# A change to a kernel

A Trainium2 kernel in Tile. Each change is traced through the code before it is run; then its result is given, and at the end why.

## The inputs

From the reference program:

~~~python
D_MODEL = 1024
BATCH = 1
SEQ = 512
DEPTH = 2
GRID_W = 64
CTX_LEN = 256
EPS = 1e-6
D_LRU = D_MODEL // 4
LRU_HEADS = 4
LRU_HEAD_DIM = D_LRU // LRU_HEADS
CONV_W = 4
LRU_C = 8.0
MLA_V = 64
MLA_NOPE = 64
MLA_ROPE = 32
MLA_QK = MLA_NOPE + MLA_ROPE
D_MLA = D_MODEL // 2
MLA_HEADS = D_MLA // MLA_V
Q_RANK = 3 * D_MODEL // 8
KV_RANK = D_MODEL // 4
ROPE_FREQS = MLA_ROPE // 4
ROPE_BASE = 10000.0
D_POOL = D_MODEL // 4
POOL_WINDOWS = (2, 4, 8, 16)
POOL_GROUPS = len(POOL_WINDOWS)
POOL_GROUP_DIM = D_POOL // POOL_GROUPS
D_MIX = D_LRU + D_MLA + D_POOL
IN_SPLITS = (D_LRU, 2 * D_LRU, 2 * D_LRU + Q_RANK, 2 * D_LRU + Q_RANK + KV_RANK,
             2 * D_LRU + Q_RANK + KV_RANK + MLA_ROPE)
D_IN = IN_SPLITS[-1] + D_POOL
D_FF = 4 * D_MODEL
Q_BLOCK = 128
kernel_name = "hybrid_rglru_mla_pool_diffusion_block"
F32 = jnp.float32
~~~

The reference program's inputs, by name, type and shape:

~~~text
x: float32 [1, 512, 1024]
c: float32 [1, 1024]
ctx: float32 [1, 256, 1024]
c_ctx: float32 [1024]
w_mod: float32 [2, 1024, 6144]
b_mod: float32 [2, 6144]
g_norm1: float32 [2, 1024]
g_norm2: float32 [2, 1024]
w_in: float32 [2, 1024, 1440]
conv_w: float32 [2, 4, 256]
conv_b: float32 [2, 256]
lru_w_a: float32 [2, 2, 4, 64, 64]
lru_b_a: float32 [2, 2, 256]
lru_w_x: float32 [2, 2, 4, 64, 64]
lru_b_x: float32 [2, 2, 256]
lru_lambda: float32 [2, 2, 256]
g_q_lat: float32 [2, 384]
w_uq: float32 [2, 384, 768]
g_kv_lat: float32 [2, 256]
w_ukv: float32 [2, 256, 1024]
g_qn: float32 [2, 96]
g_kn: float32 [2, 96]
w_pool: float32 [2, 4, 64, 64]
pool_scale: float32 [2, 256]
w_out: float32 [2, 1024, 1024]
w_ff1: float32 [2, 1024, 4096]
w_ff2: float32 [2, 4096, 1024]
~~~

## The kernel

This version passes the check below. Parts that the changes do not touch are left out, as marked.

~~~python
from contextlib import ExitStack
import numpy as np
import concourse.bass as bass
import concourse.tile as tile
from concourse import mybir
from concourse._compat import with_exitstack
F32 = mybir.dt.float32
F32R = mybir.dt.float32r
I32 = mybir.dt.int32
BF16 = mybir.dt.bfloat16
AF = mybir.ActivationFunctionType
ALU = mybir.AluOpType
AX = mybir.AxisListType
D = 1024
L = 512
C = 256
T = L + C
GAP = 2
TG = T + GAP
CTX = L + GAP
DEPTH = 2
# ... lines 22 to 27 left out
HEADS = 8
# ... lines 29 to 32 left out
KD = D // 128
W = 776
NSK = 5
FLOW = (
    "a2 acc gate inv knsq latn lsq mix p ps2 pth ptl pvt qlh qll rb t th u yh ylru z xz ya yb rr hz xr tt",
    "a2 gate latn lsq lxp mxl p ps2 pth ptl pvt qlh qll row sq t th u yl ylru z xz ya yb rr hz xr tt",
)
NSLOT, NFLOW = 29, 18
NCH = D_FF // 128
UNITS = NCH // 2
GF = 8
NGROUP = NCH // GF
# ... lines 45 to 50 stand in the diff
    "tb0 zkr f1 q0 de1 ka0 de0 q1 qz0 ro0 KP0 f1 qz1 q2 sc0 KS0 sc1 KB0 lg0 qz2 QP0 VA0 QP1 lg1 gz0 qe0 lo0 gz1 "
    "QS0 KD0 lo1 VA1 S0 KP1 QS1 S1 S2 KS1 S3 S4 X0 KB1 X1 F0 S5 S6 f1 S7 QP3 QP2 S8 KD1 QS3 X2 S9 QS2 KP2 S10 F1 "
    "S11 f1 F2 S12 X3 KS2 S13 X4 F3 S14 X5 S15 X6 F4 S16 F5 X7 QP5 S17 f1 KB2 F6 S18 S19 S20 QP4 S21 F7 X8 S22 "
    "QS4 VA2 F8 KD2 S23 KP3 VA3 S24 QS5 X9 f1 KS3 S25 X10 S26 S27 F9 X11 F10 F11 S28 E0 X12 S29 S30 QP7 S31 X13 "
# ... lines 55 to 71 left out
EARLY, LATE = (0, 1, 6, 7), (2, 3, 4, 5)
# ... lines 73 to 77 left out
def block_names():
    names = []
    for l in range(DEPTH):
# ... lines 81 to 86 left out
        names += [(l, "out", h, j) for h in range(2) for j in range(KD // 2)]
        names += [(l, "ff1", c) for c in range(NCH)]
        names += [(l, "ff2", g, m) for g in range(NGROUP) for m in range(KD)]
    return names
BLOCKS = block_names()
BLOCK_AT = {n: i for i, n in enumerate(BLOCKS)}
PRM = {}
_n = 0
for _name, _w in (("g1", 8), ("g2", 8), ("cw", 8), ("cb", 2), ("ba", 4), ("bx", 4), ("lam", 4), ("gq", 3), ("gkv", 2),
# ... lines 96 to 100 left out
NCST = 260
class Weights:
    def __init__(self, K, order, loads, splits):
        self.K, self.order, self.loads, self.splits = K, order, loads, splits
        self.at = self.loaded = self.split = 0
        self.raw, self.parts = {}, {}
        self.asked = []
    def advance(self, at):
        K, nc = self.K, self.K.nc
        while self.loaded < min(len(self.order), at + 1 + self.loads):
            name = self.order[self.loaded]
            raw = K.rawp.tile([128, 1024], F32, tag="raw", name="raw")
            K.load(raw, K.wb[BLOCK_AT[name]])
            self.raw[name] = raw
            self.loaded += 1
        while self.split < min(self.loaded, at + 1 + self.splits):
            name = self.order[self.split]
            if name[1] == "ff1":
                self.split += 1
                continue
            raw = self.raw.pop(name)
            hi = K.wp.tile([128, 1024], F32R, tag="w", name="whi")
            if name[2:] == ("kr",):
                nc.scalar.copy(hi, raw)
                r3, h3 = (t.rearrange("p (k m) -> p k m", k=KD)[:, :, 0:64] for t in (raw, hi))
                nc.vector.tensor_tensor(h3, r3, h3.bitcast(F32), ALU.subtract)
                self.parts[name] = (hi,)
                self.split += 1
                continue
            lo = K.wp.tile([128, 1024], F32R, tag="w", name="wlo")
            nc.scalar.copy(hi, raw)
            nc.vector.tensor_tensor(lo, raw, hi.bitcast(F32), ALU.subtract)
            self.parts[name] = (hi, lo)
            self.split += 1
    def get(self, name):
        if self.order is None:
            self.asked.append(name)
            return (FAKE,) if name[2:] == ("kr",) else (FAKE, FAKE)
        assert self.order[self.at] == name, (self.order[self.at], name)
        self.advance(self.at)
        self.at += 1
        self.loads = 3
        return self.parts.pop(name)
    def get_raw(self, name):
        if self.order is None:
            self.asked.append(name)
            return FAKE
        assert self.order[self.at] == name, (self.order[self.at], name)
        self.loads = 1 if self.order[min(self.at + 4, len(self.order) - 1)][1] == "ff1" else 3
        self.advance(self.at)
        self.at += 1
        return self.raw.pop(name)
class Fake:
    def __getattr__(self, name):
        return self
    def __call__(self, *a, **k):
        return self
    def __getitem__(self, i):
# ... lines 159 to 164 left out
class Kernel:
    def __init__(self, tc, args, pools, order):
        self.tc, self.nc = tc, tc.nc
        (self.x0, self.wb, self.pw, self.prm_d, self.cst_d, self.tbl, self.cvec, self.out, self.xd, self.yd, self.kd, self.xp, self.cd, self.xf, self.hd) = args
        (self.cp, self.sp, self.rawp, self.wp, self.tp, self.rowp, self.pp) = pools
        self.w = Weights(self, order, 3, 2)
        self.fill = []
        self.layer = 0
        self.stage_name, self.before, self.within = None, [], []
    def slot(self, name, dt=F32):
        tag = "f" if name in FLOW[self.layer].split() else "s"
        return self.sp.tile([128, W], dt, tag=tag, name=name, bufs=NFLOW if tag == "f" else NSLOT)
    def tiny(self, n, name="ty", tag="ty"):
        return self.tp.tile([128, n], F32, tag=tag, name=name, bufs=16)
    def psA(self, name="pa"):
        return self.pp.tile([128, 1024], F32, tag="A", name=name, bufs=2)
    def psB(self, name="pb"):
        return self.pp.tile([128, 512], F32, tag="B", name=name, bufs=4)
    def par(self, l, name, i=0):
        at, w = PRM[name]
# ... lines 185 to 191 left out
    def move(self, what, out, in_):
        if PLACE[what][self.layer] == "s":
            return self.nc.scalar.copy(out, in_)
# ... lines 195 to 200 left out
            return self.nc.gpsimd.tensor_scalar(out, in_, scale, 0.0, ALU.mult, ALU.add)
        return self.nc.vector.tensor_scalar(out, in_, scale, None, ALU.mult)
    def plus(self, what, out, in_, bias):
# ... lines 204 to 217 stand in the diff
        self.tt(name + ".l", lo[:, 0:n], src[:, 0:n], hi[:, 0:n].bitcast(F32), ALU.subtract)
        return hi, lo
    def rsqrt(self, v, n, r=None, sign=1.0):
        nc = self.nc
        ln, y, a, b = (self.tiny(n, f"rs{i}") for i in range(4))
        r = self.tiny(n, "rs4") if r is None else r
# ... lines 224 to 229 left out
    def rsqrt_dve(self, v, n, r=None, sign=1.0):
        nc = self.nc
        i, g = (self.tp.tile([128, n], I32, tag="ty", name=f"ri{j}", bufs=16) for j in range(2))
# ... lines 233 to 235 left out
        for j in range(3):
            a, b = (self.tiny(n, f"rn{k}") for k in range(2))
            o = self.tiny(n, "rn2") if r is None or j < 2 else r
            f = sign if j == 2 else 1.0
            nc.vector.tensor_tensor(a, y, y, ALU.mult)
            nc.vector.scalar_tensor_tensor(b, a, -0.5 * f, v, ALU.mult, ALU.mult)
# ... lines 242 to 247 stand in the diff
            self.tc.keep_in_program_order(ins)
    def stage(self, name, tables=None):
        if self.w.order is None:
            return
        if name == self.stage_name:
            return
        self.stage_name = name
        self.before, self.within = self.within[-8:], []
        if tables:
            self.queue(self.nc.scalar.preload_act_table_set(tables))
            self.before, self.within = self.within, []
    def queue(self, ins):
        for p in self.before:
            self.tc.add_manual_dep(ins.ins, p.name, mybir.DependencyInfo(
                mybir.DependencyClass.NoSync, mybir.DependencyReason.DATA), reason="table set")
        self.within.append(ins.ins)
    def fn(self, out, in_, func, **kw):
        ins = self.nc.scalar.activation(out, in_, func, **kw)
        if self.w.order is not None:
            self.queue(ins)
    def run_fill(self, n=1):
        for _ in range(n):
            if self.fill:
                self.fill.pop(0)()
    def consts(self):
        nc, cp = self.nc, self.cp
        self.cv = cp.tile([128, 16], F32, name="cv")
        self.load(self.cv, self.cvec)
        self.w.advance(-1) if self.w.order is not None else None
        self.cst = cp.tile([128, NCST], F32, name="cst")
        self.prm = cp.tile([128, DEPTH * NPRM], F32, name="prm")
        nc.gpsimd.dma_start(out=self.cst, in_=self.cst_d)
        nc.gpsimd.dma_start(out=self.prm, in_=self.prm_d)
        self.ident = self.cst[:, 0:128]
        self.ones = cp.tile([128, 1], F32, name="ones")
# ... lines 283 to 285 left out
        self.stage("start", "natural_log_exp_and_others")
# ... lines 287 to 291 left out
        nc.vector.tensor_tensor(self.ct[:, :, 2:4], c3, self.ct[:, :, 0:2].bitcast(F32), ALU.subtract)
    def decay(self, l):
        nc = self.nc
        at = l * NPRM + PRM["lam"][0]
# ... lines 296 to 314 left out
    def mod_block(self, l, g, n, kk):
        nc = self.nc
        hi, lo = self.w.get((l, "mod", g, n, kk))
        if kk == 0:
            self.modps = self.psB("modps")
        ps = self.modps
        for j in range(2):
            for i, w in enumerate((hi, lo)):
# ... lines 323 to 339 left out
    def mod_rows(self, todo):
        nc = self.nc
        raw, acc = {}, {}
        items = [(l, g, h * 8 + i) for l, g, h in todo for i in range(8)]
        def load(at):
            l, g, i = items[at]
            raw[at] = self.rawp.tile([128, 1024], F32, tag="raw", name="modraw")
            self.load(raw[at], self.wb[BLOCK_AT[l, "modt", g * 16 + i]])
        def item(at):
            if self.cb is None:
                self.cb = [self.wp.tile([128, 1024], F32, tag="w", name=f"cb{v}") for v in range(2)]
                for v, c in enumerate(self.cb):
# ... lines 352 to 359 left out
            r = raw.pop(at)
            junk = self.sp.tile([128, 1024], BF16, tag="f", name="junk", bufs=NFLOW)
            nv = streams(l, g)
            for v, c in enumerate(self.cb[:nv]):
                nc.vector.scalar_tensor_tensor(junk, r, 1.0, c, ALU.mult, ALU.mult,
                                               accum_out=acc[l, g][:, v * 16 + i:v * 16 + i + 1])
            if i % 8 == 7:
                h = slice(i - 7, i + 1)
# ... lines 368 to 379 left out
        at = l * NPRM + PRM[f"g{which}"][0]
# ... lines 381 to 386 left out
    def square(self, k, x, n, pool=False):
        nc = self.nc
        def sq_of(o):
            if pool:
                nc.gpsimd.tensor_tensor(o[:, 0:n], x[:, 0:n], x[:, 0:n], ALU.mult)
            else:
                nc.scalar.activation(o[:, 0:n], x[:, 0:n], AF.Square)
# ... lines 394 to 396 left out
        else:
            sq = self.slot("sq")
            sq_of(sq)
            add = nc.vector if k == KD - 1 else self.at("sq.a")
            add.tensor_tensor(self.acc[:, 0:n], self.acc[:, 0:n], sq[:, 0:n], ALU.add)
    def scaled(self, k, x, s, sh, ctx):
        nc = self.nc
        hi, lo = self.slot("xh", F32R), self.slot("xl", F32R)
        if sh is not None:
            nc.gpsimd.tensor_copy(hi[:, L:CTX], sh[:, :, k])
            nc.gpsimd.tensor_tensor(lo[:, L:CTX], sh[:, :, k], hi[:, L:CTX].bitcast(F32), ALU.subtract)
        for v, a, b, e in ((0, 0, 0, L),) + (((1, L, CTX, C),) if ctx else ()):
            sc = s[:, v, k:k + 1]
            nc.scalar.activation(hi[:, b:b + e], x[:, a:a + e], AF.Copy, scale=sc)
            nc.vector.scalar_tensor_tensor(lo[:, b:b + e], x[:, a:a + e], sc, hi[:, b:b + e].bitcast(F32),
                                           ALU.mult, ALU.subtract)
        return hi, lo
    def token_sums(self, sq, cols, ps, at, step, nt, first, last):
        nc = self.nc
        n = cols.shape[1] if self.w.order is not None else 1
        for tt in range(nt):
            o = at + tt * step
            nc.tensor.matmul(ps[:, o:o + n], lhsT=sq[:, tt * 128:(tt + 1) * 128], rhs=cols, start=first, stop=last)
    def norm_sums(self, ctx):
        nc = self.nc
        nt = 6 if ctx else 4
        ps = self.psB("nsum")
        self.token_sums(self.acc, self.ones, ps, 0, 1, nt, True, True)
        v = self.tiny(nt)
        nc.vector.tensor_scalar(v, ps[:, 0:nt], 1.0 / D, EPS, ALU.mult, ALU.add)
        return self.rsqrt(v, nt)
    def spread(self, r, nt):
        nc = self.nc
        out = []
        for a, b in ((0, 4), (4, nt)):
# ... lines 432 to 437 left out
            out.append(ps)
        return out
    def norm_spread(self, r, ctx):
        nc = self.nc
        ps = self.spread(r, 6 if ctx else 4)
        rb = self.slot("rb")
        nc.gpsimd.memset(rb[:, L:CTX], 1.0)
        nc.scalar.copy(rb[:, 0:L], ps[0])
        if ctx:
            nc.scalar.copy(rb[:, CTX:TG], ps[1][:, 0:C])
        return rb
    def gemm_mod(self, ps, w, xs, ctx, hook=None, ks=KORD, shift=True):
        if ctx and not shift:
            segs = [(ps[:, 0:512], slice(0, 512)), (ps[:, CTX:TG], slice(CTX, TG))]
        elif ctx:
            segs = [(ps[:, 0:512], slice(0, 512)), (ps[:, 512:TG], slice(512, TG))]
        else:
            segs = [(ps[:, 256:512], slice(0, 256)), (ps[:, 512:CTX + 256], slice(256, CTX))]
        for at, k in enumerate(ks):
            if at == 4 and hook:
                hook()
            wk = [t[:, k * 128:(k + 1) * 128] for t in w]
            if len(wk) == 1:
                for i in range(2):
                    for p, c in segs:
                        self.nc.tensor.matmul(p, lhsT=wk[0], rhs=xs[k][i][:, c], start=k == 0 and i == 0,
                                         stop=k == KD - 1 and i == 1)
                continue
            self.mm3(wk, xs[k], [(p, slice(0, 128), c) for p, c in segs], k == 0, k == KD - 1)
    def scaled_out(self, ps, ctx, name="t"):
# ... lines 468 to 471 left out
        nc.vector.tensor_tensor(t[:, 0:n], ps[:, o:o + n], self.rb[:, 0:n], ALU.mult)
        return t
    def biased(self, t, dst, ctx, func=AF.Identity):
        nc = self.nc
        nc.scalar.activation(dst[0], t[:, 0:L], func, bias=t[:, L:L + 1])
        if ctx:
            nc.scalar.activation(dst[1], t[:, CTX:TG], func, bias=t[:, L + 1:L + 2])
    def in_tile(self, l, m, ctx, hook=None):
        w = self.w.get((l, "in", m))
        ps = self.psA("inps")
# ... lines 482 to 562 left out
    def pool_mix(self, l, i, ps, ctx):
# ... lines 564 to 566 left out
        for v in range(2 if ctx else 1):
# ... lines 568 to 576 left out
            def step(src, lo, hi, s, p0):
                o = self.slot("ps2")
                self.tt("pool", o[p0:128, lo:hi], src[p0:128, lo - s:hi - s], src[p0:128, lo + s:hi + s], ALU.add)
                return o
# ... lines 581 to 594 left out
    def pool_out(self, l, i, mixed, ctx):
        nc = self.nc
        ps = self.psA("plps")
        if i == 0:
            raw = self.rawp.tile([128, 1024], F32, tag="raw", name="pwraw")
# ... lines 600 to 618 left out
        ps = self.psB("lsum")
# ... lines 620 to 666 left out
    def key_rope(self, z, tk):
        nc = self.nc
        low = self.slot("krl")
# ... lines 670 to 674 left out
        ps = self.psB("krs")
# ... lines 676 to 685 left out
    def values(self, l, pp, half, kvn, w, vt):
        nc = self.nc
        ps = self.psA("vps")
# ... lines 689 to 694 left out
        for q in range(2):
            t = self.slot("vt", F32R)
            t4 = t[:, 0:T].rearrange("p (t f d) -> p t f d", t=3, f=4)
            src = ps[:, 0:T].rearrange("p (t f d) -> p t f d", t=3, f=4)[:, :, q * 2:q * 2 + 2, :]
# ... lines 699 to 717 left out
        ps = self.psB("kns")
# ... lines 719 to 762 left out
        ps = self.psB("qs")
# ... lines 764 to 769 left out
    def scores(self, q, k, qt, keys):
        nc = self.nc
        if keys == T:
            ps = self.psA("sc")
            segs = [(ps[:, 0:512], slice(0, 512)), (ps[:, 512:T], slice(512, T))]
        else:
            ps = self.psB("scc")
            segs = [(ps[:, 0:C], slice(L, T))]
        cq = slice(qt * 128, (qt + 1) * 128)
        self.mm3(q, k, [(p, cq, c) for p, c in segs], True, True)
# ... lines 780 to 809 left out
    def weigh(self, h, pt, vt, keys, y, c0):
        nc = self.nc
        odd = h % 2
        ps = self.psB("pv")
# ... lines 814 to 823 left out
        other = slice(0, 64) if odd else slice(64, 128)
# ... lines 825 to 827 left out
    def first_tiles(self):
        nc = self.nc
        s = self.cp.tile([128, 2, 8], F32, name="s0")
        X, self.xs, w, ps = [], [], [], [None, None]
        def half(h):
# ... lines 833 to 864 left out
        self.rb = self.norm_spread(r, True)
# ... lines 866 to 879 left out
    def first_bias(self, w, ts, st):
# ... lines 881 to 895 left out
        for i, t in enumerate(ts):
            nc.vector.tensor_tensor(t[:, L:CTX], pt[:, i * 4:i * 4 + 2], b[:, i * 2:i * 2 + 2], ALU.add)
    def mixer(self, l):
        nc = self.nc
        self.layer = l
        last = l == DEPTH - 1
        ctx = not last
        n = T if ctx else L
        nt = 6 if ctx else 4
        ps, z, xc, xcs, mixed, gates, hs, ts = {}, {}, {}, {}, {}, {}, {}, {}
        vt, wp, st, qn, ys, soft, pts, one = {}, {}, {}, {}, {}, {}, {}, {}
        seq = [(h, j) for h in range(HEADS) for j in ((0, 1, 2) if ctx else (0, 1))]
        def tile_in(name):
            if name in ("lx0", "lx1") and l == 0:
                if name == "lx0":
                    one["first"] = self.first_tiles()
                    ts.update(enumerate(one["first"][1]))
                return
            hook = None
            if name == "lx1":
                def hook():
                    self.rb = self.norm_spread(one["r"], True)
            wide = name[:2] in ("lx", "kv", "kr")
            ps[name] = self.in_tile(l, name, ctx or wide, hook)
            if name == "lx0":
                one["r"] = self.norm_sums(True)
        def bias(i):
            if l == 0:
                self.first_bias(*one["first"])
        def out(i):
            if l:
                ts[i] = self.scaled_out(ps.pop(f"lx{i}"), True)
        def conv(i):
            xc[i] = self.lru_conv(l, i, ts.pop(i))
            xcs[i] = self.split("xc", xc[i], T)
# ... lines 931 to 934 left out
        def gate(i):
            self.stage(f"sig{l}")
            if i == 0:
                one["gw"] = self.w.get((l, "gate"))
# ... lines 939 to 947 left out
        def decay(i):
            self.stage(f"exp{l}")
# ... lines 950 to 959 left out
        def scan(i):
            self.stage(f"sqrt{l}")
            hs[i] = self.lru_scan(gates.pop(i))
        def lru_out(i):
            self.stage(f"gelu{l}")
            self.spill(l, i, self.lru_out(hs.pop(i), z["lg", i], n), n)
        def keys(p):
            wp[p] = self.w.get((l, "pair", p))
            st[p] = {"sq": self.key_part(l, p, one["kvn"], wp[p], one["kx"])}
# ... lines 969 to 974 left out
        def query(h):
            st[h // 2]["q", h % 2], st[h // 2]["sq", h % 2] = self.query_part(h, qn, wp[h // 2], ctx)
        def query_scale(h):
            st[h // 2]["r", h % 2] = self.query_scale(st[h // 2].pop(("sq", h % 2)), ctx, h < 2)
        def values(i):
            if i == 0:
                one["vw"] = self.w.get((l, "v"))
            self.values(l, i // 2, i % 2, one["kvn"], one["vw"], vt)
        def score(i):
            self.stage(f"att{l}", "natural_log_exp_and_others")
            h, j = seq[i // 2]
# ... lines 986 to 989 left out
        def turn(i):
            pts[i] = self.transposed([soft.pop(2 * i), soft.pop(2 * i + 1)], C if seq[i][1] == 2 else T)
        def weigh(i):
            h, j = seq[i]
# ... lines 994 to 996 left out
        def fill(k):
            if not last:
                self.run_fill(k)
        parts, wo, pss = {}, {}, {}
        segs = [(slice(0, 512), slice(0, 512)), (slice(512, T), slice(512, T))][:2 if ctx else 1]
        streams = ((0, 0, L), (1, L, C))[:2 if ctx else 1]
        def y_part(k):
            if k not in parts:
# ... lines 1005 to 1009 left out
                parts[k] = self.split("y" if k in LATE else "ye", y, n)
            return parts[k]
        def project(h, m, ks):
            half = (EARLY, LATE)[h]
            if (h, m) not in pss:
                if m % 2 == 0:
                    wo[h] = self.w.get((l, "out", h, m // 2))
                pss[h, m] = self.psA("wo"), wo[h]
            acc, w = pss[h, m]
            for k in ks:
                i = m % 2 * 4 + half.index(k)
                wk = [t[:, i * 128:(i + 1) * 128] for t in w]
                self.mm3(wk, y_part(k), [(acc[:, a], slice(0, 128), b) for a, b in segs], k == half[0], k == half[-1])
        def add_to(h, i, src):
# ... lines 1024 to 1026 left out
            self.load(x[:, 0:n], src[m, :, 0:n])
# ... lines 1028 to 1032 left out
        def early(i):
# ... lines 1034 to 1036 left out
        def late(m):
            project(1, m, LATE[:-1])
        steps = {"bi": bias, "ot": out, "cv": conv, "tb": tables, "pm": pool, "ga": gate, "kn": kv_norm, "ka": kv_apply,
                 "po": pool_out, "de": decay, "ro": rope, "qz": q_z, "qe": q_eps, "gz": gelu_z, "sc": scan, "lo": lru_out,
                 "KP": keys, "KS": key_sums, "KB": key_scale, "KD": key_done, "QP": query, "QS": query_scale,
                 "VA": values, "S": score, "X": turn, "F": weigh, "E": early, "L": late, "f": fill}
        for token in ORDER[l].split():
            if token in MIX_TILES:
                tile_in(token)
            elif token[0] == "z":
# ... lines 1047 to 1050 left out
        fill(len(self.fill))
        ff = self.ff = FeedForward(self, l)
        for i in range(KD):
# ... lines 1054 to 1056 left out
            elif (1, i) not in pss:
                project(1, i, LATE)
            ff.stream(i, add_to(1, i, self.xp[l]))
    def mod_items(self, l, g):
        items = []
        for nn in (nn for nn in range(4) if not by_rows(l, g, nn // 2)):
            for kk in range(4):
                items.append(lambda nn=nn, kk=kk: self.mod_block(l, g, nn, kk))
        return items
    def run(self):
        nc = self.nc
        self.mod, self.cl, self.cb = {}, {}, None
        self.consts()
        for g in (1, 2):
            self.fill += self.mod_items(0, g)
        self.fill += self.mod_rows([(0, g, h) for g in (1, 2) for h in range(2) if (g, h) != (2, 1) and by_rows(0, g, h)])
        self.mixer(0)
        self.fill += self.mod_rows([(0, 2, 1)] + [(1, g, h) for g in range(3) for h in range(2)])
        self.ff.run()
        self.mixer(1)
        self.ff.run()
class FeedForward:
    def __init__(self, K, l):
        self.K, self.nc, self.l = K, K.nc, l
        self.last = l == DEPTH - 1
        self.ctx = not self.last
        self.n = T if self.ctx else L
        self.nh = self.n // 2
        self.n1 = self.nh + 2
        self.s, self.sh = K.norm_scale(l, 2)
        self.xq = [None] * (KD // 2)
        self.z, self.h = {}, {}
# ... lines 1089 to 1095 stand in the diff
    def stream_ops(self, blocks, n, q):
        nc, sub = self.nc, ALU.subtract
        b11, b12, b21, b22 = blocks
        def part(p, src):
            q[p] = self.K.slot("xq", F32R)
            self.parts(q[p][:, 0:n], q[p][:, n:2 * n], src)
        t = {}
        for ps in ((5, 6), (7, 4)):
            s = self.K.slot("tt")
            for i, p in enumerate(ps):
                t[p] = s[:, i * n:(i + 1) * n]
        part(1, b11)
        part(2, b21)
        nc.gpsimd.tensor_tensor(t[5], b12, b11, sub)
        nc.gpsimd.tensor_tensor(t[6], b22, t[5], sub)
        part(6, t[6])
        part(5, t[5])
        nc.gpsimd.tensor_tensor(t[7], b22, b12, sub)
        nc.gpsimd.tensor_tensor(t[4], b21, t[6], sub)
# ... lines 1115 to 1157 stand in the diff
            nc.scalar.activation(z[:, c:c + e], x[:, t:t + e], AF.Copy, scale=self.s[:, v, m:m + 1])
        gap = z[:, 0:2 * self.n1].rearrange("p (h c) -> p h c", h=2)[:, :, self.nh:self.n1]
        sh = self.sh[:, :, m].unsqueeze(1) if self.ctx else self.sh[:, 0, m:m + 1].unsqueeze(1)
        nc.gpsimd.tensor_copy(gap, sh.to_broadcast([128, 2, 2]))
        K.square(m, x, self.n)
        if i % 2:
            j = i // 2
            n1 = self.n1
            z1, z2 = self.z.pop(j), self.z.pop(j + KD // 2)
# ... lines 1167 to 1175 stand in the diff
        rb = K.slot("rb")
        gap = rb[:, 0:2 * self.n1].rearrange("p (h c) -> p h c", h=2)[:, :, self.nh:self.n1]
        nc.gpsimd.memset(gap, 1.0)
        for c, e, v, t in self.pieces(2):
            nc.scalar.copy(rb[:, c:c + e], ps[v][:, t - v * L:t - v * L + e])
        self.rb = rb
    def load_hidden(self, c):
        K, n = self.K, self.n
        z = K.slot("hz")
        K.load(z[:, 0:n], K.hd[self.l, c, :, 0:n])
        hi, lo = K.slot("hh", F32R), K.slot("hl", F32R)
        self.parts(hi[:, 0:n], lo[:, 0:n], z[:, 0:n])
        self.h[c] = hi, lo
    def second(self, g, m):
        K, nc = self.K, self.nc
        w = K.w.get((self.l, "ff2", g, m))
        ps = K.psA("f2")
        segs = [(ps[:, 0:512], slice(0, 128), slice(0, 512))]
        if self.ctx:
# ... lines 1195 to 1201 stand in the diff
            nc.vector.scalar_tensor_tensor(x[:, a:a + e], ps[:, a:a + e], gate[:, v, 8 + m:9 + m], x[:, a:a + e],
                                           ALU.mult, ALU.add)
        if g + 1 < NGROUP:
            return
        if self.last:
            nc.sync.dma_start(out=K.out[m], in_=x[:, 0:L])
        else:
            K.xs[m] = K.scaled(m, x, K.s1, K.sh1, True)
            K.square(m, x, T)
            nc.gpsimd.dma_start(out=K.xd[m], in_=x[:, 0:L])
    def run(self):
        K = self.K
        fills = len(K.fill)
        early = min(fills, 20)
# ... lines 1216 to 1241 stand in the diff
            K.load(self.x[m][:, 0:self.n], K.xf[self.l, m, :, 0:self.n])
        ticks = (NGROUP - 1) * KD
        for g in range(NGROUP):
            for i, m in enumerate(KORD):
                if g + 1 == NGROUP and i == 0 and not self.last:
                    K.s1, K.sh1 = K.norm_scale(self.l + 1, 1)
                    K.xs = [None] * KD
                self.second(g, m)
                if g + 1 < NGROUP:
                    self.load_hidden(GROUPS[g + 1][i])
                    fill(early + (fills - early) * (g * KD + i + 1) // ticks)
            for c in GROUPS[g]:
# ... lines 1254 to 1297 stand in the diff
    global _ORDER
    if _ORDER is None:
        k = Kernel(FAKE, (FAKE,) * 15, (FAKE,) * 7, None)
        k.run()
        _ORDER = k.w.asked
    return _ORDER
@with_exitstack
def hybrid_backbone_kernel(ctx: ExitStack, tc, *args):
# ... lines 1306 to 1312 stand in the diff
    pp = ctx.enter_context(tc.tile_pool(name="ps", bufs=2, space=bass.MemoryType.PSUM))
    dp = ctx.enter_context(tc.tile_pool(name="dram", bufs=1, space=bass.MemoryType.DRAM))
    xd = dp.tile([KD, 128, L], F32, name="xd")
    yd = dp.tile([DEPTH, 4, 128, T], F32, name="yd")
    kd = dp.tile([DEPTH, NPAIR, 2, T], F32, name="kd")
    xp = dp.tile([DEPTH, KD, 128, T], F32, name="xp")
    cd = dp.tile([2, D], F32, name="cd")
    xf = dp.tile([DEPTH, KD, 128, T], F32, name="xf")
    hd = dp.tile([DEPTH, NCH, 128, T], F32, name="hd")
    k = Kernel(tc, args + (xd, yd, kd, xp, cd, xf, hd), (cp, sp, rawp, wp, tp, rowp, pp), weight_order())
    k.run()
def _tables():
# ... lines 1325 to 1338 left out
    for i, w in enumerate(WINDOWS):
# ... lines 1340 to 1357 left out
def _layout(i):
# ... lines 1359 to 1361 left out
    for l in range(DEPTH):
# ... lines 1363 to 1371 left out
        for m in MIX_TILES:
# ... lines 1373 to 1378 left out
            wb[BLOCK_AT[l, "in", m]] = _rows(cols, KD)
        gate = wb[BLOCK_AT[l, "gate"]]
        for d in range(2):
            for g, name in enumerate(("lru_w_a", "lru_w_x")):
# ... lines 1383 to 1394 left out
        for h, ks in enumerate((EARLY, LATE)):
            rows = np.concatenate([i["w_out"][l][k * 128:(k + 1) * 128] for k in ks])
            for j in range(KD // 2):
                wb[BLOCK_AT[l, "out", h, j]] = np.concatenate(
                    [_rows(rows[:, m * 128:(m + 1) * 128], 4) for m in KORD[2 * j:2 * j + 2]], axis=1)
        for c in range(D_FF // 128):
            wb[BLOCK_AT[l, "ff1", c]] = _rows(i["w_ff1"][l][:, c * 128:(c + 1) * 128], KD)
        for g, cs in enumerate(GROUPS):
            rows = np.concatenate([i["w_ff2"][l][c * 128:(c + 1) * 128] for c in cs])
            for m in range(KD):
                wb[BLOCK_AT[l, "ff2", g, m]] = _rows(rows[:, m * 128:(m + 1) * 128], GF)
# ... lines 1406 to 1414 left out
        put("cb", i["conv_b"][l])
# ... lines 1416 to 1426 left out
    x0 = np.zeros((KD, 128, T), np.float32)
    x0[:, :, :L] = i["x"][0].T.reshape(KD, 128, L)
    x0[:, :, L:] = i["ctx"][0].T.reshape(KD, 128, C)
    cvec = np.stack([i["c"][0].reshape(KD, 128), i["c_ctx"].reshape(KD, 128)], axis=-1).transpose(1, 0, 2).reshape(128, 16)
# ... lines 1431 to 1433 left out
def kernel(**inputs):
# ... lines 1435 to 1440 left out
    for name, a in _layout({k: np.asarray(v) for k, v in inputs.items()}):
        arrays[f"in_{name}_dram"] = a
        args.append(nc.dram_tensor(f"in_{name}_dram", a.shape, _mybir.dt.from_np(a.dtype), kind="ExternalInput").ap())
    args.append(nc.dram_tensor("out_0_dram", (KD, 128, L), F32, kind="ExternalOutput").ap())
# ... lines 1445 to 1449 left out
~~~

## The check

Each version is built for the chip and then run in the instruction-level simulator with its race detector on. The run must end, and the outputs must be finite and agree with the reference within bounds. A version can fail by a data race, a semaphore race, a deadlock, NaN or inf, wrong values, a read of memory that it has not written, or a refusal by the build. The simulator fills memory that was never written with NaN and refuses most reads of bytes that still belong to an earlier tile. Tile gives a tile its slot at its first write; tiles of one tag take their slots in the order in which the code first writes them, while other ready work may be reordered; a deadlock over slots is found when the kernel is built. The race detector takes semaphore waits and drains, with what follows from them, as order. Queue order serves between TensorE's matmuls and transposes, except in the row-tile case below; on another engine it does not order a compute instruction's write after an earlier compute instruction's read, whatever the distance. It also counts as data races, when nothing orders them, two engines on one PSUM bank and 32-partition quadrant, reads included; two matmuls from different row tiles of one tiling mode into one bank and quadrant; and two Pool instructions in which different Q7 cores both read or both write the same 16 partitions, the cores being counted from each operand's start partition. A wait on an engine's compute instruction covers its earlier compute instructions. Most reads of SBUF or PSUM bytes last written under another tensor's name are refused, padding included.

## Change 1, to the kernel above

~~~diff
--- before.py
+++ after.py
@@ -45,6 +45,7 @@
 GROUPS = tuple(tuple(u + h * UNITS for u in range(g * GF // 2, (g + 1) * GF // 2) for h in range(2)) for g in range(NGROUP))
 KORD = tuple(j + h * KD // 2 for j in range(KD // 2) for h in range(2))
 FIRST, LATER = (1, 2, 6, 5, 7), (3, 4)
+SUMS, HIGH, LOW = 7, 6, 5
 MIX_TILES = ("lx0", "lx1", "pu0", "pu1", "kv0", "kv1", "kr", "q0", "q1", "q2", "lg0", "lg1")
 ORDER = (
     "lx0 lx1 ot1 f2 bi0 ot0 pu0 cv0 cv1 pm0 f1 pu1 ga0 f2 kv0 f4 po0 f1 pm1 kv1 zkv0 zkv1 f4 ga1 kr po1 f1 kn0 "
@@ -204,14 +205,16 @@
         if PLACE[what][self.layer] == "s":
             return self.nc.scalar.activation(out, in_, AF.Identity, bias=bias)
         return self.nc.vector.tensor_scalar(out, in_, bias, None, ALU.add)
-    def mm3(self, lhs, rhs, segs, first, last):
+    def mm3(self, lhs, rhs, segs, first, last, pin=False):
         nc = self.nc
         (lh, ll), (rh, rl) = lhs, rhs
         passes = ((lh, rh), (lh, rl), (ll, rh))
         for i, (a, b) in enumerate(passes):
             for ps, ca, cb in segs:
-                nc.tensor.matmul(ps, lhsT=a[:, ca], rhs=b[:, cb],
-                                 start=first and i == 0, stop=last and i == 2)
+                ins = nc.tensor.matmul(ps, lhsT=a[:, ca], rhs=b[:, cb],
+                                       start=first and i == 0, stop=last and i == 2)
+                if pin:
+                    self.pin(ins)
     def split(self, name, src, n):
         hi, lo = self.slot(name + "h", F32R), self.slot(name + "l", F32R)
         self.move(name + ".h", hi[:, 0:n], src[:, 0:n])
@@ -242,6 +245,9 @@
             nc.vector.scalar_tensor_tensor(o, b, 1.5 * f, y, ALU.add, ALU.mult)
             y = o
         return y
+    def pin(self, ins):
+        if self.w.order is not None:
+            self.tc.keep_in_program_order(ins)
     def load(self, out, in_):
         ins = self.nc.sync.dma_start(out=out, in_=in_)
         if self.w.order is not None:
@@ -1089,7 +1095,11 @@
         self.rb = None
         self.pieces = lambda g: [(0, self.nh, 0, 0), (self.nh + g, L - self.nh, 0, self.nh)] + (
             [(L + g, C, 1, L)] if self.ctx else [])
-        self.jobs = [Hidden(self, u) for u in range(UNITS)]
+        jobs = [Hidden(self, u) for u in range(UNITS)]
+        self.uses = []
+        for job, prev in zip(jobs + [None], [None] + jobs):
+            new = [(job, p) for p in FIRST] if job else []
+            self.uses += new[:1] + ([(prev, p) for p in LATER] if prev else []) + new[1:]
     def parts(self, hi, lo, src):
         self.nc.scalar.copy(hi, src)
         self.nc.vector.tensor_tensor(lo, src, hi.bitcast(F32), ALU.subtract)
@@ -1115,43 +1125,26 @@
         part(7, t[7])
         part(3, b22)
         part(4, t[4])
-    def weight_ops(self, names, w):
-        nc, K = self.nc, self.K
-        a, t = [], {}
-        def part(p, src):
-            w[p] = K.wp.tile([128, 1024], F32R, tag="w", name="wo")
-            self.parts(w[p][:, 0:512], w[p][:, 512:1024], src)
-        def begin():
-            for name in names:
-                r = K.w.get_raw(name)
-                a.extend([r[:, 0:512], r[:, 512:1024]])
-            for ps in ((7, 6), (3,)):
-                s = K.rawp.tile([128, 512 * len(ps)], F32, tag=f"ws{len(ps)}", name="ws", bufs=1)
-                for i, p in enumerate(ps):
-                    t[p] = s[:, i * 512:(i + 1) * 512]
-            nc.vector.tensor_tensor(t[7], a[0], a[2], ALU.subtract)
-            nc.gpsimd.dma_start(out=a[2], in_=a[3], accum_op=ALU.add)
-            part(1, a[0])
-        def second():
-            nc.vector.tensor_tensor(t[6], a[2], a[0], ALU.subtract)
-            part(6, t[6])
-        def third():
-            nc.vector.tensor_tensor(t[3], a[1], t[6], ALU.subtract)
-            part(7, t[7])
-        return [begin, lambda: part(2, a[1]), second, lambda: part(5, a[2]), third, lambda: part(3, t[3]),
-                lambda: part(4, a[3])]
+    def stage(self, at):
+        K, nc = self.K, self.nc
+        for lead, step in ((SUMS + 1, "begin"), (SUMS, "sums"), (HIGH, "high"), (LOW, "low")):
+            i = at + lead
+            if 0 <= i < len(self.uses):
+                job, p = self.uses[i]
+                if step != "begin" or p == 1:
+                    getattr(job, step)(p)
     def product(self, ps, p, w, n, start):
         for k in range(KD // 2):
             wh, wl = (w[p][:, h * 512 + k * 128:h * 512 + (k + 1) * 128] for h in range(2))
             xh, xl = self.xq[k][p][:, 0:n], self.xq[k][p][:, n:2 * n]
             for j, (a, b) in enumerate(((wh, xh), (wh, xl), (wl, xh))):
-                self.nc.tensor.matmul(ps, lhsT=a, rhs=b, start=start and k == 0 and j == 0,
-                                      stop=k == KD // 2 - 1 and j == 2, skip_group_check=True)
+                ins = self.nc.tensor.matmul(ps, lhsT=a, rhs=b, start=start and k == 0 and j == 0,
+                                            stop=k == KD // 2 - 1 and j == 2, skip_group_check=True)
+                if k == 0 and j == 0:
+                    self.K.pin(ins)
     def stream(self, i, x):
         K, nc = self.K, self.nc
         m = KORD[i]
-        if i == 0:
-            self.head = list(self.jobs[0].prep)
         nc.gpsimd.dma_start(out=K.xf[self.l, m, :, 0:self.n], in_=x[:, 0:self.n])
         z = self.z[m] = K.slot("xz")
         for c, e, v, t in self.pieces(2):
@@ -1167,9 +1160,8 @@
             q = self.xq[j] = {}
             self.stream_ops((z1[:, 0:n1], z1[:, n1:2 * n1], z2[:, 0:n1], z2[:, n1:2 * n1]), n1, q)
         if i >= KD - 2:
-            for step in self.head[:4 if i == KD - 2 else None]:
-                step()
-            del self.head[:4]
+            for at in range(-SUMS - 1, -3) if i == KD - 2 else range(-3, 0):
+                self.stage(at)
     def norm_spread(self, r):
         K, nc = self.K, self.nc
         ps = K.spread(r, self.n // 128)
@@ -1195,7 +1187,7 @@
             segs.append((ps[:, 512:T], slice(0, 128), slice(512, T)))
         for j, c in enumerate(GROUPS[g]):
             wk = [t[:, j * 128:(j + 1) * 128] for t in w]
-            K.mm3(wk, self.h[c], segs, j == 0, j == GF - 1)
+            K.mm3(wk, self.h[c], segs, j == 0, j == GF - 1, j == 0)
         x = self.x[m]
         gate = K.mod[self.l, 2].rearrange("p (v j) -> p v j", v=2)
         for v, a, e in ((0, 0, L), (1, L, C))[:2 if self.ctx else 1]:
@@ -1216,26 +1208,26 @@
         def fill(upto):
             while fills - len(K.fill) < upto:
                 K.run_fill()
-        prev = None
-        for i, job in enumerate(self.jobs + [None]):
-            nxt = list(self.jobs[i + 1].prep) if i + 1 < len(self.jobs) else (
-                [lambda c=c: self.load_hidden(c) for c in GROUPS[0]] if job else [])
-            seq = [(job, p) for p in FIRST] if job else []
-            late = [(prev, p) for p in LATER] if prev else []
-            seq = seq[:1] + late + seq[1:]
-            for at, (jb, p) in enumerate(seq):
-                jb.do(p)
-                if i == 0 and p == 6:
-                    r = K.norm_sums(self.ctx)
-                if i == 0 and p == 7:
-                    self.norm_spread(r)
-                upto = -(-len(nxt) // (len(seq) - at))
-                for step in nxt[:upto]:
-                    step()
-                del nxt[:upto]
-            if job:
-                fill(early * (i + 1) // UNITS)
-            prev = job
+        later, groups = [], list(GROUPS[0])
+        for at, (job, p) in enumerate(self.uses):
+            job.mm(p)
+            self.stage(at)
+            if p == FIRST[-1]:
+                fill(early * (job.u + 1) // UNITS)
+            now, later = later, []
+            job.evacuate(p, later)
+            for step in now:
+                step()
+            if job.u == 0 and p == 6:
+                r = K.norm_sums(self.ctx)
+            if job.u == 0 and p == 7:
+                self.norm_spread(r)
+            if job.u == UNITS - 1 and p in (1, 2, 6, 5):
+                for c in groups[:2]:
+                    self.load_hidden(c)
+                del groups[:2]
+        for step in later:
+            step()
         self.x = {}
         for m in KORD:
             self.x[m] = K.slot("xr")
@@ -1254,44 +1246,76 @@
                 del self.h[c]
 class Hidden:
     def __init__(self, ff, u):
-        self.ff, self.u, self.w = ff, u, {}
-        self.prep = ff.weight_ops([(ff.l, "ff1", c) for c in (u, u + UNITS)], self.w)
-    def do(self, p):
+        self.ff, self.u, self.w, self.src = ff, u, {}, {}
+    def begin(self, p):
         ff, K, nc = self.ff, self.ff.K, self.ff.nc
+        a = self.a = []
+        for c in (self.u, self.u + UNITS):
+            r = K.w.get_raw((ff.l, "ff1", c))
+            a.extend([r[:, 0:512], r[:, 512:1024]])
+        self.src = {1: a[0], 2: a[1], 4: a[3], 5: a[2]}
+        self.sum(7, a[0], a[2])
+        nc.gpsimd.dma_start(out=a[2], in_=a[3], accum_op=ALU.add)
+    def sum(self, p, a, b):
+        K = self.ff.K
+        t = self.src[p] = K.rawp.tile([128, 512], F32, tag="ws", name="ws", bufs=3)
+        K.pin(K.nc.vector.tensor_tensor(t, a, b, ALU.subtract))
+    def sums(self, p):
+        a = self.a
+        if p == 6:
+            self.sum(6, a[2], a[0])
+        elif p == 3:
+            self.sum(3, a[1], self.src[6])
+    def high(self, p):
+        K = self.ff.K
+        self.w[p] = K.wp.tile([128, 1024], F32R, tag="w", name="wo")
+        K.pin(K.nc.scalar.copy(self.w[p][:, 0:512], self.src[p]))
+    def low(self, p):
+        K, w = self.ff.K, self.w[p]
+        K.pin(K.nc.vector.tensor_tensor(w[:, 512:1024], self.src[p], w[:, 0:512].bitcast(F32), ALU.subtract))
+    def mm(self, p):
+        ff, K = self.ff, self.ff.K
         n = ff.n1
         if p == 1:
             self.bank = K.psA("f1")
-            self.ya, self.yb = K.slot("ya"), K.slot("yb")
-        b1, b3 = self.bank[:, 0:n], self.bank[:, 512:512 + n]
         if p == 2:
             self.other = K.psB("f1")
-        ps = {2: self.other[:, 0:n] if p == 2 else None, 5: b3, 3: b3}.get(p, b1)
-        ff.product(ps, p, self.w, n, p in (1, 2, 5))
-        half = slice(0, n), slice(n, 2 * n)
+        b1, b3 = self.bank[:, 0:n], self.bank[:, 512:512 + n]
+        self.ps = {2: self.other[:, 0:n] if p == 2 else None, 5: b3, 3: b3}.get(p, b1)
+        ff.product(self.ps, p, self.w, n, p in (1, 2, 5))
+    def evacuate(self, p, later):
+        ff, K = self.ff, self.ff.K
+        n, ps = ff.n1, self.ps
+        copy = K.nc.scalar.copy
         if p == 1:
-            nc.scalar.copy(self.ya[:, half[0]], ps)
+            self.ya, self.yb = K.slot("ya"), K.slot("yb")
+        (a0, a1), (b0, b1) = ([y[:, 0:n], y[:, n:2 * n]] for y in (self.ya, self.yb))
+        def op(*a):
+            K.pin(K.nc.vector.tensor_tensor(*a))
+        if p == 1:
+            K.pin(copy(a0, ps))
         elif p == 6:
-            nc.scalar.copy(self.ya[:, half[1]], ps)
+            K.pin(copy(a1, ps))
         elif p == 5:
-            nc.scalar.copy(self.yb[:, half[1]], ps)
+            K.pin(copy(b1, ps))
         elif p == 2:
-            nc.vector.tensor_tensor(self.ya[:, half[0]], ps, self.ya[:, half[0]], ALU.add)
+            op(a0, ps, a0, ALU.add)
         elif p == 7:
-            nc.vector.tensor_tensor(self.yb[:, half[1]], ps, self.yb[:, half[1]], ALU.add)
+            op(b1, ps, b1, ALU.add)
         elif p == 3:
-            nc.vector.tensor_tensor(self.ya[:, half[1]], ps, self.ya[:, half[1]], ALU.add)
-            nc.vector.tensor_tensor(self.ya[:, 0:2 * n], self.ya[:, 0:2 * n], ff.rb[:, 0:2 * n], ALU.mult)
-            self.out(self.u, self.ya)
+            op(a1, ps, a1, ALU.add)
+            op(self.ya[:, 0:2 * n], self.ya[:, 0:2 * n], ff.rb[:, 0:2 * n], ALU.mult)
+            later.append(lambda: self.out(self.u, self.ya))
         else:
-            nc.vector.tensor_tensor(self.yb[:, half[0]], ps, ff.rb[:, half[0]], ALU.mult)
-            nc.vector.tensor_tensor(self.yb[:, half[1]], self.yb[:, half[1]], ff.rb[:, half[1]], ALU.mult)
-            self.out(self.u + UNITS, self.yb)
+            op(b0, ps, ff.rb[:, 0:n], ALU.mult)
+            op(b1, b1, ff.rb[:, n:2 * n], ALU.mult)
+            later.append(lambda: self.out(self.u + UNITS, self.yb))
     def out(self, c, y):
         ff, K, nc = self.ff, self.ff.K, self.ff.nc
         r = K.slot("rr")
         for at, e, v, t in ff.pieces(2):
-            nc.scalar.activation(r[:, t:t + e], y[:, at:at + e], AF.Relu, bias=y[:, ff.nh + v:ff.nh + v + 1])
-        nc.scalar.activation(r[:, 0:ff.n], r[:, 0:ff.n], AF.Square)
+            K.pin(nc.scalar.activation(r[:, t:t + e], y[:, at:at + e], AF.Relu, bias=y[:, ff.nh + v:ff.nh + v + 1]))
+        K.pin(nc.scalar.activation(r[:, 0:ff.n], r[:, 0:ff.n], AF.Square))
         nc.scalar.dma_start(out=K.hd[ff.l, c, :, 0:ff.n], in_=r[:, 0:ff.n])
 _ORDER = None
 def weight_order():
@@ -1306,7 +1330,7 @@
     nc = tc.nc
     cp = ctx.enter_context(tc.tile_pool(name="const", bufs=1))
     sp = ctx.enter_context(tc.tile_pool(name="slots", bufs=47))
-    rawp = ctx.enter_context(tc.tile_pool(name="raw", bufs=5))
+    rawp = ctx.enter_context(tc.tile_pool(name="raw", bufs=6))
     wp = ctx.enter_context(tc.tile_pool(name="wts", bufs=10))
     tp = ctx.enter_context(tc.tile_pool(name="tiny", bufs=32))
     rowp = ctx.enter_context(tc.tile_pool(name="rows", bufs=2))
~~~

### Trace

**Step 1. The diff, in order.**
- Constants `SUMS, HIGH, LOW = 7, 6, 5`: leads of the new weight pipeline.
- `mm3(..., pin=False)` and `Kernel.pin`: optional `keep_in_program_order` on matmuls.
- `FeedForward.__init__`: flat list `self.uses`.
- `weight_ops` goes. `stage(at)` comes, with steps `begin`, `sums`, `high`, `low`; they touch `raw`, `ws` and `w` tags.
- `product`: first matmul of each product pinned.
- `stream`: last two calls run `stage` for -8..-4, then -3..-1.
- `second`: matmuls of j == 0 pinned.
- `run`: loop over `uses`: `mm`, `stage`, fill, `evacuate`, postponed `out`.
- `Hidden`: split into methods. ACT and DVE work pinned; `ws` is [128, 512] with three buffers.
- `rawp`: 5 to 6 buffers.

**Step 2. The list `uses`.** D_FF is 4096, so NCH = 32 and UNITS = 16. Job 0 gives indices 0..4 = p 1, 2, 6, 5, 7. Then 5 = (1,1), 6 = (0,3), 7 = (0,4), 8..11 = (1,2),(1,6),(1,5),(1,7), 12 = (2,1). Generally (j,1) sits at 5 + 7(j-1). The end is 96 = (14,1), 97 = (13,3), 98 = (13,4), 99 = (14,2), 100 = (14,6), 101 = (14,5), 102 = (14,7), 103 = (15,1), 104 = (14,3), 105 = (14,4), 106 = (15,2), up to 111 = (15,4). That is 112 uses, each of seven parts once per job.

**Step 3. Are the parts ready before use?** at = -8: `begin` of job 0. at = -6: `high` for index 0. at = -5: `sum(6, ...)`, `high` 1, `low` 0. at = -1: index 6 = (0,3), `sum(3, a[1], self.src[6])`, and `src[6]` was made at -5. `low(i)` comes at i-5, before `mm(i)`. Every source is written before it is read. The algebra also matches: 7 = a0-a2, a2 += a3, 6 = a2-a0, 3 = a1-t6, 4 = a3, 5 = a2.

**Step 4. PSUM.** `psA` has 2 x 2 banks and `psB` has 4, eight in all, unchanged. `b1` holds p 1, 6, 7, 4; `b3` holds 5, 3; `other` holds 2. Starts are on p 1, 2 and 5, each the first in its bank. `evacuate` follows its `mm` in the code, and Tile orders the next accumulating matmul after that read. The ACT or DVE read of a bank and the next matmul into it thus form a real dependency: (j,7) waits for the copy after (j,6), since both use `b1`.

**Step 5. Raw slots.** At `begin` of job 2 (at = 4), job 1 holds 2 (until at 9), job 2 holds 2, and one is prefetched: 5 of 6. Near the end `self.loads` becomes 3, so a load may have to wait for job 13's raw tiles. Those are released by `sums` and `low` work whose input is already present. A late load delays, but this count alone forms no cycle. `ws` with three slots: for job j order is 7, 6, 3. Tile 7 of the next job reuses the slot of 7 after `low` of (j,7), which is emitted earlier: job 0's at -1, job 2's `begin` at 4. Job 1's 7 at -3 makes three live tiles with job 0's 7 and 6. Its 6 comes at index 9-7 = 2, and job 0's 3 at -1 takes the slot of 6 only if that is free. Tile 3 reads tile 6, so it needs another slot: live are 7(0), 6(0), 7(1) and 3(0).
Does 7(0) get free first? `low` of index 4 is emitted at -1, after `sum(3)` in the same `stage`, since `sums` precedes `low`. That `low` is pinned on DVE behind `sum(3)`.

**Step 6. Run that count exactly.** DVE order of pinned work: -8: sum 7(0). -5: sum 6(0), low 0. -4: low 1. -3: sum 7(1) (`begin` of index 5), low 2. -2: low 3. -1: `sums` of index 6, sum 3(0), then low 4. Low 2 is p 6 of job 0, the third index, and reads `src[6]`. Tile 6(0) is also an input of sum 3(0), so it stays live until that instruction completes. Tile 7(0) stays live until low 4 has run. Tile 7(1) stays live until (1,7) at 11-5 = 6. So at sum 3(0) all three `ws` slots are held: 7(0), 6(0), 7(1). The new tile's first write is sum 3(0). It needs one of them; 6(0) is released only by sum 3(0) itself, 7(0) only by low 4, which `K.pin` places behind it, and 7(1) by still later work.

**Step 7. Can anything open this?** `rawp.tile([128, 512], F32, tag="ws", name="ws", bufs=3)` gives exactly three slots. Is 7(1) really written before 3(0)? `begin` runs at -3 under `lead = 8`, with `self.sum(7, a[0], a[2])` pinned, while `sums` for index 6 runs at -1. Tiles of one tag are first written in code order. The same holds in each later period in which a next job begins: at 4 sum 7(2), at 6 sum 3(1) (index 13), low 11 = (1,7) also at 6 but after `sums`. The cycle is sum 3(0) -> slot -> low 4 -> pinned order -> sum 3(0). The meaning of `keep_in_program_order` is taken from its name and from its use on loads.

**Step 8. Tag `w`, ten slots.** At `begin` of job 15 (at = 95) `advance` splits two `ff2` blocks, four tiles held until `second`, whose first matmuls are pinned behind index 111. In layer 0 the `cb` pair appears to hold two more; four stay for the parts. `high` of 106, at = 100, then needs `mm(102)`. That needs the ACT copy after (14,6), pinned behind this same `high`. This is a second possible cycle, resting on `cb` lines partly left out.

**Step 9. Space and operands.** Raw grows 4096 bytes, and `ws` stays at 6144 in all. Slots 47 x 3104 = 145888, w 40960, raw with ws 30720, sum 217568. The rest of `cp`, `tp` and `rowp` is not printed, so the total cannot be formed. Pool touches no PSUM; the new operands are legal SBUF or PSUM reads by ACT and DVE.

**Step 10. Weighing.** No unordered access or unwritten read appears. The first fault met is the `ws` cycle of steps 6 and 7, in layer 0 before the first product, on every schedule that keeps the pins. The `w` cycle would come later. The forecast is a deadlock over slots found when the kernel is built; an overflow of space is the lesser alternative.

Verdict before the run: it deadlocks (chance of passing: 10 in 100).

### Result

The version deadlocked.

~~~text
DeadlockException: Deadlock detected!
Tile raw_5088 (needed by I-5089, InstDMACopy from kernel.py::252) is waiting for a slot of tag 'raw' (without tag= or offset=, a tile's tag is its name) of pool 'raw' (bufs=6); all of that tag's slots are held by raw_4635, raw_4744, raw_4849, raw_4967, raw_4969, raw_5086.
Tile ws_4980 (needed by I-4981, InstTensorTensor from kernel.py::1262) is waiting for a slot of tag 'ws' (without tag= or offset=, a tile's tag is its name) of pool 'raw' (bufs=3); all of that tag's slots are held by ws_4889, ws_4894, ws_4971.
If the tiles on a line above must be live at the same time, raise bufs= for their tag or give some of them another tag.
  line 1469, in kernel: with _tile.TileContext(nc, schedule_with_timeline_sim=True) as tc:
~~~

## Trying a fix

Steps 6 and 7 found it: `ws_4980` is sum 3(0), its holders 7(0), 6(0), 7(1); the stalled `raw_5088` load follows. Emitting `low` before `sums` frees 7(0). Step 8's `w` cycle at `high` 106 likely follows; splitting one `ff2` block fewer ahead opens it.

~~~diff
--- before.py
+++ after.py
@@ -141,5 +141,5 @@
         self.advance(self.at)
         self.at += 1
-        self.loads = 3
+        self.loads, self.splits = 3, 2
         return self.parts.pop(name)
     def get_raw(self, name):
@@ -149,4 +149,5 @@
         assert self.order[self.at] == name, (self.order[self.at], name)
         self.loads = 1 if self.order[min(self.at + 4, len(self.order) - 1)][1] == "ff1" else 3
+        self.splits = 1
         self.advance(self.at)
         self.at += 1
@@ -1128,5 +1129,5 @@
     def stage(self, at):
         K, nc = self.K, self.nc
-        for lead, step in ((SUMS + 1, "begin"), (SUMS, "sums"), (HIGH, "high"), (LOW, "low")):
+        for lead, step in ((SUMS + 1, "begin"), (LOW, "low"), (SUMS, "sums"), (HIGH, "high")):
             i = at + lead
             if 0 <= i < len(self.uses):
~~~

At -1, low 4 now releases 7(0) before sum 3(0); later periods repeat this within three `ws` slots. At 95 two `w` tiles go to `ff2`, and with two for `cb` six remain, so `high` of i needs only `mm` of i-6. No pool grows. The left-out fill lines may hold more `raw` tiles than counted, and the unprinted space total may still overflow; both weigh less than the two cycles closed. Chance of passing: 77 in 100.

The patched version passed the check.

The pass confirms that three `ws` slots suffice once `low` precedes `sums` in `stage`; the patched version was not run on a chip. The patch cures the fault and keeps the pipeline and its pins. In exchange, sum 3 stands behind low 4, and one `ff2` block fewer is split at the last `get_raw`. The two hunks on `self.splits` rest on left-out `cb` lines, and no run tested the reordering in `stage` without them, so whether they were needed is open.

## Why change 1 failed

A tile takes its slot at its first write, so that write cannot be pinned ahead of the last read which frees the only slot it can get. This follows from the stated Tile behaviour and from the pins of the code. Before the change, part 3 had a tag of its own, `ws1`, apart from the `ws2` tile shared by 7 and 6, and `K.pin` did not hold this work in order.

On a chip. The build stops while the instructions are being ordered, so no program exists and nothing reaches a chip.

The trace in hindsight. One sentence of step 5 is false as worded: tile 7 of the next job does not come after `low` of (j,7). Job 1's is written at -3 and that `low` is emitted at -1; the figures given there are for job 2's tile. The step's next sentences count it rightly. Steps 5 to 7 decided it, with the three holders, the order inside one `stage`, and the pins on the vector engine. Step 5's five raw tiles hold for an unstalled run; the message's six likely include job 0's pair.

Step 7 took `keep_in_program_order` from its name; the results support that reading. Step 8's `w` cycle did not show in a run and rests on `cb` lines left out; the patched version sets `self.splits = 1` in `get_raw`, so two `w` tiles rather than four are taken at 95. Step 9's total stayed open before the run; the patched version, with the same pools, passed.

To carry over. When work is software-pipelined with pinned order, list the live tiles of each tag at each first write, the next job's early tile included, and check that the slot needed does not wait for a reader that itself waits on that write, by a pin or through other work.
